# A change to a kernel

A Trainium2 kernel in raw Bass. Each change is traced through the code before it is run; then its result is given, and at the end why.

## The inputs

From the reference program:

~~~python
D_MODEL = 1024
BATCH = 1
SEQ = 1024
DEPTH = 1
DEC_BATCH = 8
DEC_SEQ = 4
PAST_LEN = 2048
PAGE_SIZE = 128
H_A = 8
DH_A = 64
W_A = H_A * DH_A
Q_BLOCK = 128
H_B = 8
DH_B = 64
W_B = H_B * DH_B
DECAY_LORA = 64
AAA_LORA = 64
GATE_LORA = 128
GN_EPS = 64e-5
N_GROUPS = 4
EXPERTS_PER_GROUP = 8
N_EXPERTS = N_GROUPS * EXPERTS_PER_GROUP
TOP_K_IN_GROUP = 2
D_EXPERT = 256
ROUTE_BLOCK = 256
NORM_EPS = 1e-6
FOX_COLS = 3 * W_A + H_A
RW_COLS = 3 * W_B + DECAY_LORA + AAA_LORA + GATE_LORA
GATE_COLS = 2 * D_MODEL
IN_COLS = FOX_COLS + RW_COLS + GATE_COLS
FOX_SPLITS = (W_A, 2 * W_A, 3 * W_A)
RW_SPLITS = (W_B, 2 * W_B, 3 * W_B, 3 * W_B + DECAY_LORA, 3 * W_B + DECAY_LORA + AAA_LORA)
kernel_name = "fox_rwkv7_hier_moe_step"
~~~

The reference program's inputs, by name, type and shape:

~~~text
x_prompt: float32 [1, 1024, 1024]
x_sample: float32 [8, 4, 1024]
cache_k: float32 [1, 160, 128, 8, 64]
cache_v: float32 [1, 160, 128, 8, 64]
cache_logf: float32 [1, 160, 128, 8]
page_table: int32 [8, 16]
state_wkv: float32 [1, 8, 8, 64, 64]
state_shift: float32 [1, 8, 1792]
norm_mix: float32 [1, 1024]
w_in: float32 [1, 1024, 5384]
b_f: float32 [1, 8]
mu_rw: float32 [1, 1792]
w0: float32 [1, 512]
w2: float32 [1, 64, 512]
a0: float32 [1, 512]
a2: float32 [1, 64, 512]
g2: float32 [1, 128, 512]
k_k: float32 [1, 512]
k_a: float32 [1, 512]
r_k: float32 [1, 8, 64]
lnx_w: float32 [1, 512]
lnx_b: float32 [1, 512]
p_a: float32 [1, 512, 1024]
p_b: float32 [1, 512, 1024]
w_o: float32 [1, 1024, 1024]
norm_ffn: float32 [1, 1024]
w_grp: float32 [1, 1024, 4]
w_exp: float32 [1, 1024, 32]
we_gate: float32 [1, 32, 1024, 256]
we_up: float32 [1, 32, 1024, 256]
we_down: float32 [1, 32, 256, 1024]
norm_final: float32 [1024]
~~~

## The kernel

This version passes the check below. Parts that the changes do not touch are left out, as marked.

~~~python
from contextlib import ExitStack, contextmanager
from itertools import accumulate
import numpy as np
import concourse.bass as bass
from concourse import mybir
P = 128
D = 1024
KD = D // P
SEQ, NB, TS = 1024, 8, 4
NS = NB * TS
NT = SEQ + NS
TT = SEQ // P
NTT = TT + 1
# ... lines 14 to 16 left out
NPG = PAST // PAGE
NE, GR, EPG, DE = 32, 4, 8, 256
R = 96
EARLY = 2
# ... lines 21 to 39 left out
F32, BF16, I32 = mybir.dt.float32, mybir.dt.bfloat16, mybir.dt.int32
ALU, ACT = mybir.AluOpType, mybir.ActivationFunctionType
X = mybir.AxisListType.X
ds = bass.ds
# ... lines 44 to 50 left out
LEVELS = [1, 2, 4, 8, 16, 32]
def shape_constants():
# ... lines 53 to 79 left out
    out["expert_id"] = np.broadcast_to(np.arange(NE, dtype=np.float32)[None, :], (P, NE))
    out["is_sample"] = (np.arange(P) < NS).astype(np.float32)[:, None]
    out["beyond"] = np.where(np.arange(P) < NS, 0.0, 1e7).astype(np.float32)[:, None]
    out["token"] = (np.arange(NTT)[None, :] * P + np.arange(P)[:, None]).astype(np.float32)
    return out
CONSTS = shape_constants()
CONST_AT, _n = {}, 0
for _name, _a in CONSTS.items():
    CONST_AT[_name] = (_n, _n + _a.shape[1])
    _n += _a.shape[1]
NCONST = _n
class Shared:
    pass
class Steps:
    def __init__(self, sem):
        self.sem, self.n = sem, 0
    def done(self, ins):
        ins.then_inc(self.sem, 1)
        self.n = self.n + 1
    def settle(self, eng):
        eng.wait_ge(self.sem, self.n)
    def then(self, eng, ins):
        self.done(ins)
        self.settle(eng)
def build(nc, a, upto=99):
    with ExitStack() as ctx:
        e = Shared()
        e.nc, e.a, e.ctx = nc, a, ctx
        e.sems = {}
        def sem(name):
            if name not in e.sems:
                e.sems[name] = nc.alloc_semaphore(name=name)
            return e.sems[name]
        e.sem = sem
# ... lines 114 to 119 stand in the diff
        e.causalb = e.sb("causalb", [P, P], BF16)
        e.ones = e.sb("ones", [P, SEQ])
        e.eps = e.sb("eps", [P, 2])
        e.v = lambda name: e.vec[:, VEC_AT[name][0]:VEC_AT[name][1]]
        e.c = lambda name: e.const[:, CONST_AT[name][0]:CONST_AT[name][1]]
        e.c_rows = nc.dram_tensor("c_rows", (H, SEQ), F32, kind="Internal").ap()
        dram = lambda name, shape, dt=F32: nc.dram_tensor(name, shape, dt, kind="Internal").ap()
        e.CAP = NT
        e.table_d = dram("expert_table", (NE * e.CAP, 4), I32)
        e.gate_d = dram("gate_rows", (2 * KD + HP, P, NT))
        e.xn_d = dram("xn_rows", (P, KD, NT))
        e.lf_d = dram("lf_rows", (H, NB * PAST))
        e.h_d, e.y2_d = dram("h_rows", (NTT * P, D)), dram("y2", (2 * NT, D))
        rows = e.sb("rows", [P, (KD + HP) * NT])
        e.xnT = rows[:, 0:KD * NT].rearrange("p (k n) -> p k n", k=KD)
        e.oaT = rows[:, KD * NT:].rearrange("p (k n) -> p k n", k=HP)
        e.x1 = rows[:, 0:NTT * D].rearrange("p (t d) -> p t d", t=NTT)
        e.beside_x1 = rows[:, NTT * D:]
        for n, stage in enumerate(STAGES):
            if n <= upto:
                stage(e)
            if len(e.sems) > 100:
                nc.clear_and_free_semaphores(list(e.sems.values()))
                nc.all_engine_barrier()
                e.sems.clear()
@contextmanager
def memory(e):
    with ExitStack() as ctx:
        sb = lambda name, shape, dt=F32: ctx.enter_context(e.nc.sbuf_tensor(name, shape, dt))
        ps = lambda name, shape, dt=F32: ctx.enter_context(e.nc.psum_tensor(name, shape, dt))
        yield sb, ps
def pairs(eng, count, body):
    with eng.Fori(0, count // 2) as i:
        for b in range(2):
            body(2 * i + b, i, b)
    if count % 2:
        body(count - 1, count // 2, 0)
TILE_ORDER = (7, 0, 6, 1, 5, 2, 4, 3)
PAGES_KEPT, PAGES_OVER_XN = 10, 16
RING = PAGES_KEPT + PAGES_OVER_XN
SLOT = 8
BG = 4
CHUNKS = NPG // 2
SLOTS = [x for _g in range(NB // BG) for x in ([("keys", _g, _n) for _n in range(CHUNKS)] + [("first", _g, 0)]
                                              + [("values", _g, _n) for _n in range(CHUNKS)])]
def stage_fox(e):
    nc, a, sem = e.nc, e.a, e.sem
    N3 = NT // 3
    st = e.steps["dve"]
    UNITS_A = [(p, t) for p in range(HP) for t in TILE_ORDER]
    NU = len(UNITS_A)
    vec_loaded, const_loaded, table_loaded = sem("vec_loaded"), sem("const_loaded"), sem("table_loaded")
    x_loaded = [sem(f"x_loaded{k}") for k in range(KD)]
    w_loaded = [sem(f"qk_w_loaded{b}") for b in range(4)]
    wf_loaded, wv_loaded, spilled = sem("wf_loaded"), sem("wv_loaded"), sem("xn_spilled")
    ones_set, masks_set = sem("ones_set"), sem("masks_set")
    squared, sq_added, xg_even, xg_odd = sem("x_squared"), sem("x_sq_added"), sem("xg_even"), sem("xg_odd")
    sums_made, std_ready, spread_set, rs_turned = sem("x_sums"), sem("x_std"), sem("rs_spread"), sem("rs_turned")
    rb_act, rb_dve, xn_ready = sem("rb_act"), sem("rb_dve"), sem("xn_ready")
    made, qk_act, qk_dve = sem("qk_made"), sem("qk_act"), sem("qk_dve")
# ... lines 180 to 197 left out
    with memory(e) as (sb, ps), nc.Block() as block:
# ... lines 199 to 201 left out
        table, index = sb("table", [P, NB * NPG], I32), sb("page_index", [P, NB * NPG], I32)
        column, rms = sb("page_column", [P, 1], I32), sb("rms", [P, 2, NTT])
# ... lines 204 to 255 left out
        def slots_of(u):
            double = (TT + 1, 2 * TT + 1)
            first = u + sum(x < u for x in double)
            return range(first, first + 1 + (u in double))
        def prob_side(g, c):
            return 9 * g + c
        @block.sync
        def _(sp):
# ... lines 264 to 270 left out
            for j in range(4, 2 * HP):
                sp.wait_ge(made, j - 3)
# ... lines 273 to 277 left out
            def load_page(i):
                n = sp.value_load(table[0:1, entry(i):entry(i) + 1], min_val=0, max_val=a["cache_v"].shape[0] - 1)
# ... lines 280 to 323 left out
        @block.gpsimd
        def _(pool):
            pages_of = lambda cache: cache.rearrange("n p h d -> (n p) (h d)") if len(cache.shape) == 4 else cache.rearrange("n p x -> (n p) x")
            rows = a["cache_v"].shape[0] * PAGE
            def fetch(out, source, column):
                return pool.indirect_dma_start(out=out, out_offset=None, in_=source,
                                               in_offset=bass.IndirectOffsetOnAxis(ap=index[:, column:column + 1], axis=0),
                                               bounds_check=rows - 1, oob_is_err=False)
# ... lines 332 to 336 left out
            pool.dma_start(table[:], a["page_table"].to_broadcast([P, NB * NPG])).then_inc(table_loaded, 16)
# ... lines 338 to 340 left out
            pool.indirect_dma_start(out=lf.rearrange("p h t -> p (h t)"), out_offset=None,
                                    in_=a["cache_lfT"].rearrange("n h t -> n (h t)"),
                                    in_offset=bass.IndirectOffsetOnAxis(ap=column[:, 0:1], axis=0),
                                    bounds_check=a["cache_lfT"].shape[0] - 1, oob_is_err=False).then_inc(lf_loaded, 16)
# ... lines 345 to 347 left out
            pool.tensor_scalar(index[:], table[:], float(PAGE), e.c("token")[:, 0:1], ALU.mult, ALU.add).then_inc(index_set, 1)
# ... lines 349 to 357 left out
            for x in range(len(SLOTS)):
                kind, g, n = SLOTS[x]
                if kind != "first":
                    first = RING + page_slot(g, kind, n) * SLOT
                    for i in range(first + 1, min(first + SLOT, NB * NPG * 2), 2):
                        load_page(i)
        @block.tensor
        def _(pe):
# ... lines 366 to 377 left out
            project(0, xg, range(KD)).then_inc(made, 1)
# ... lines 379 to 393 left out
            project(1, xg, range(4, KD)).then_inc(made, 1)
            for j in range(2, 2 * HP):
# ... lines 396 to 399 left out
                project(j, e.xnT, range(KD)).then_inc(made, 1)
# ... lines 401 to 576 left out
            def slot(x):
# ... lines 578 to 580 left out
                elif kind == "first":
# ... lines 582 to 595 left out
        @block.scalar
        def _(act):
# ... lines 598 to 609 left out
            act.activation(std[:, 0:TT], fa[:, 1, 500:500 + TT], ACT.Sqrt, scale=1.0 / D, bias=e.eps[:, 0:1])
            act.activation(std[0:NS, TT:NTT], fa[0:NS, 1, 500 + TT:501 + TT], ACT.Sqrt, scale=1.0 / D,
# ... lines 612 to 614 left out
            for j in range(2, 2 * HP):
                act.wait_ge(made, j + 1)
# ... lines 617 to 664 left out
        @block.vector
        def _(dve):
# ... lines 667 to 694 left out
            def keep_raw(j):
                dve.wait_ge(made, j + 1)
# ... lines 697 to 702 left out
            for j in range(2, 2 * HP):
                dve.wait_ge(made, j + 1)
# ... lines 705 to 820 left out
            def slot(x):
# ... lines 822 to 824 left out
                elif kind == "first":
# ... lines 826 to 848 left out
def stage_rwkv_front(e):
    nc, a, sem = e.nc, e.a, e.sem
    e.obT = e.sb("obT", [P, HP, NT])
    e.sample, e.sample_decay = e.sb("sample_cols", [P, 22, NS]), e.sb("sample_decay", [P, HP, NB])
    e.rw_mem = e.ctx.enter_context(ExitStack())
    rw = lambda name, shape: e.rw_mem.enter_context(nc.sbuf_tensor(name, shape, F32))
# ... lines 855 to 860 left out
    made, kept = sem("rw_made"), sem("rw_kept")
# ... lines 862 to 873 left out
    with memory(e) as (sb, ps), nc.Block() as block:
# ... lines 875 to 885 left out
        @block.sync
        def _(sp):
# ... lines 888 to 892 left out
            for n in range(2, len(ORDER)):
                sp.wait_ge(made, 2 * (n - 1))
# ... lines 895 to 898 left out
        @block.tensor
        def _(pe):
# ... lines 901 to 904 left out
            for u in range(NU):
# ... lines 906 to 917 left out
                mm.then_inc(made, 1)
# ... lines 919 to 940 left out
        @block.scalar
        def _(act):
            for u in range(NU):
                n, half = divmod(u, 2)
                act.wait_ge(made, u + 1)
# ... lines 946 to 973 left out
                if u - 2 in at_s:
                    p = at_s[u - 2]
                    t1 = t1s[p % 2]
                    act.wait_ge(cum_ready, p + 1)
                    act.activation(t2[:], t3[:], ACT.Exp, scale=-1.0).then_inc(exps, 1)
                    act.activation(t1[:], t1[:], ACT.Exp)
# ... lines 980 to 985 left out
        @block.vector
        def _(dve):
# ... lines 988 to 1012 left out
            for p in range(HP):
                r, k = e.rho[:, p], e.gamma[:, p]
                t1 = t1s[p % 2]
# ... lines 1016 to 1026 left out
                st.then(dve, dve.tensor_tensor(e.beta[:, p], e.alpha[:, p], t1[:], ALU.mult))
                st.then(dve, dve.tensor_scalar(t1[:], t1[:], 1.0, e.v("k_a")[:, p:p + 1], ALU.subtract, ALU.mult))
                st.then(dve, dve.scalar_tensor_tensor(k, t1[:], 1.0, k, ALU.add, ALU.mult))
# ... lines 1030 to 1032 left out
                dve.tensor_tensor(t1[:, m], t3[:, m], t0[:, m], ALU.subtract).then_inc(cum_ready, 1)
# ... lines 1034 to 1039 left out
                dve.tensor_tensor(e.alpha[:, p, m], e.alpha[:, p, m], t1[:, m], ALU.mult)
# ... lines 1041 to 1050 left out
def stage_rwkv_scan(e):
    nc, a, sem = e.nc, e.a, e.sem
# ... lines 1053 to 1060 left out
    NL = len(LEVELS) - 1
    with memory(e) as (sb, ps), nc.Block() as block:
# ... lines 1063 to 1066 left out
        lt, ltm = sb("lt", [P, HP, C]), sb("ltm", [P, NL, HP, C])
# ... lines 1068 to 1090 left out
        @block.sync
# ... lines 1092 to 1107 left out
        @block.gpsimd
# ... lines 1109 to 1111 left out
        @block.tensor
        def _(pe):
# ... lines 1114 to 1143 left out
            def grams(c):
                at = slice(c * C, c * C + C)
                after(pe, q["kept_tok"], 2 * c)
                after(pe, q["t_upd"], NL * c)
# ... lines 1148 to 1160 left out
            def level_y(c, l):
# ... lines 1162 to 1164 left out
                after(pe, q["t_upd"], c * NL + l)
                each(lambda p, hs: ypv[hs, p], lambda p, hs: ltm[hs, l, p], lambda p, hs: tl[hs, p]).then_inc(q["made_y"], 1)
            def level_z(c, b, l):
                if l == 0:
                    pe.wait_ge(q["kept_v"], c + 1)
                pe.wait_ge(q["kept_y"], c * NL + l + 1)
                if l < NL - 1:
# ... lines 1172 to 1182 left out
            def u(c, b):
                pe.wait_ge(q["kept_x"], c + 1)
                pe.wait_ge(q["t_upd"], NL * (c + 1))
# ... lines 1186 to 1248 left out
        @block.scalar
        def _(act):
# ... lines 1251 to 1260 left out
            for c in range(NCH + 1):
                b, m = c % 2, c - 1
                A, B = c < NCH, c > 0
                def keep_y(l):
                    act.wait_ge(q["made_y"], c * NL + l + 1)
# ... lines 1266 to 1301 left out
        @block.vector
        def _(dve):
            dve.memset(state[:], 0.0).then_inc(q["state_ready"], 1)
            def prepare(c, b):
# ... lines 1306 to 1316 left out
                for l in range(NL):
# ... lines 1318 to 1323 left out
            def update(c, b, l):
                n = c * NL + l
# ... lines 1326 to 1328 left out
                if l < NL - 1:
# ... lines 1330 to 1382 left out
def stage_mix(e):
    nc, a, sem = e.nc, e.a, e.sem
    st = e.steps["dve"]
    e.rw_mem.close()
    e.count = e.sb("count", [1, NE + 1], I32)
    e.mix_mem = e.ctx.enter_context(ExitStack())
    e.late = e.mix_mem.enter_context(nc.sbuf_tensor("late", [P, KD * (NT + D + GR + NE)], F32))
    e.mixedT = e.late[:, 0:KD * NT].rearrange("p (k n) -> p k n", k=KD)
    e.wo = e.late[:, KD * NT:KD * (NT + D)].rearrange("p (k n) -> p k n", k=KD)
    e.wr = e.late[:, KD * (NT + D):].rearrange("p (k n) -> p k n", k=KD)
# ... lines 1393 to 1396 left out
    made, gated, summed, used = sem("mix_made"), sem("mix_gated"), sem("mix_summed"), sem("mix_used")
# ... lines 1398 to 1408 left out
    with memory(e) as (sb, ps), nc.Block() as block:
# ... lines 1410 to 1413 left out
        empty = sb("empty", [P, NE * e.CAP // P * 4], I32)
# ... lines 1415 to 1434 left out
        @block.sync
        def _(sp):
            for r in range(2 * KD):
# ... lines 1438 to 1450 left out
                if r == 3:
                    sp.wait_ge(table_zero, 1)
                    sp.dma_start(e.table_d.rearrange("(p n) c -> p (n c)", p=P), empty[:]).then_inc(table_set, 16)
# ... lines 1454 to 1458 left out
        @block.gpsimd
        def _(pool):
            pool.memset(empty[:], 1 << 24).then_inc(table_zero, 1)
        @block.tensor
        def _(pe):
            def product(n, weights, src):
# ... lines 1465 to 1469 left out
                mm.then_inc(made, 1)
# ... lines 1471 to 1551 left out
        @block.scalar
# ... lines 1553 to 1560 left out
        @block.vector
        def _(dve):
# ... lines 1563 to 1625 left out
            def branch_a(n):
                j, at = n // 2, n % 2 * HN
                dve.wait_ge(gated, j + 1)
                dve.wait_ge(made, n + 1)
                dve.tensor_tensor(e.mixedT[:, j, at:at + HN], gate[:, j % 2, at:at + HN], banks[n % NBK][:],
                                  ALU.mult).then_inc(used, 1)
            def branch_b(n):
# ... lines 1633 to 1635 left out
                dve.wait_ge(made, n + 1)
# ... lines 1637 to 1660 left out
                if n == 14:
                    keep_o()
                    add_state(0)
                if n == 15:
                    add_state(1)
            mixed_s = e.mixedT[:, :, SEQ:NT]
            dve.wait_ge(sample_made, 1)
            dve.wait_ge(gated, KD)
            st.then(dve, dve.tensor_tensor(mixed_s, gs[:, 0:KD], sp_bank[:, 0], ALU.mult))
            for n in range(2 * KD, 4 * KD):
                branch_b(n)
                if n == 2 * KD:
                    centre()
                if n in (2 * KD + 1, 2 * KD + 2):
                    add_state(n - 2 * KD + 1)
                if n == 2 * KD + 8:
                    finish()
            dve.wait_ge(sample_made, 2)
            dve.wait_ge(gated, 2 * KD)
            ps_s = part[:, 0, 0:KD * NS].rearrange("p (j n) -> p j n", j=KD)
            dve.wait_ge(summed, 2 * KD)
            st.then(dve, dve.tensor_tensor(ps_s, gs[:, KD:], sp_bank[:, 1], ALU.mult))
            st.then(dve, dve.tensor_tensor(mixed_s, mixed_s, ps_s, ALU.add))
def stage_out_and_route(e):
    nc, a, sem = e.nc, e.a, e.sem
    st = e.steps["dve"]
    x_loaded = [sem(f"xr_loaded{b}") for b in range(3)]
    made, added, sq, std, rstd = sem("wo_made"), sem("x1_added"), sem("x1_sq"), sem("x1_std"), sem("x1_rstd")
    h_ready, h_stored, h_turned, hT_ready, logits_made, logits_kept = (
        sem("h_ready"), [sem(f"h_stored{b}") for b in range(2)], sem("h_turned"), sem("hT_ready"), sem("logits_made"), sem("logits_kept"))
    r_exp_in, r_exped, r_exp2_in, r_exped2, m_ready, ranked = (sem("r_exp_in"), sem("r_exped"), sem("r_exp2_in"),
                                                              sem("r_exped2"), sem("r_m_ready"), sem("r_ranked"))
    ent_ready, scattered, w_early = sem("ent_ready"), sem("scattered"), sem("moe_w_early")
# ... lines 1694 to 1699 stand in the diff
        spare = e.obT[:].rearrange("p h n -> p (h n)")
        hx = spare[:, 0:2 * D].rearrange("p (b n) -> p b n", b=2)
        hT = spare[:, 2 * D:4 * D].rearrange("p (b k n) -> p b k n", b=2, k=KD)
        junk = e.beside_x1[:, 0:D]
        stat = sb("h_stat", [P, 3, NTT])
        lg = sb("logits", [P, NTT, GR + NE])
        n9 = lambda name, k=NE: sb(f"r_{name}", [P, NTT, k])
        gd, eq, ohg, bias4 = n9("gd", GR), n9("eq", GR), n9("ohg", GR), n9("bias4", GR)
        el, cand, o1, o2, both, tmp = (n9(x) for x in "el cand o1 o2 both tmp".split())
        prev = sb("r_prev", [P, NTT + 1, NE])
        s = sb("r_small", [P, 16, NTT])
        slot = sb("slot", [P, NTT, 2], I32)
        ent = sb("ent", [P, NTT, 2, 4], I32)
        total = sb("r_total", [P, NE + 1])
        xp = [ps(f"x1_p{b}", [P, 2, 512]) for b in range(2)]
        hp = ps("h_p", [P, KD, P])
        lp = ps("lg_p", [P, 512])
        rp = ps("rank_p", [P, 512])
        @block.sync
        def _(sp):
            for b in range(3):
                sp.dma_start(e.x1[:, 3 * b:3 * b + 3], a["x"][3 * b * P:(3 * b + 3) * P, :].rearrange("(t p) d -> p t d", p=P)
                             ).then_inc(x_loaded[b], 16)
            for u in range(EARLY):
                sp.dma_start(e.wgu_early[:, u], a["we_gu"][u]).then_inc(w_early, 16)
                sp.dma_start(e.wd_early[:, u], a["we_down"][u]).then_inc(w_early, 16)
# ... lines 1726 to 1731 stand in the diff
            def out(t, part):
                n = min(P, NT - t * P)
                if part == 0 and t >= 2:
                    pe.wait_ge(added, t - 1)
                for k in range(part * KD // 2, (part + 1) * KD // 2):
                    for c in range(2):
                        mm = pe.matmul(xp[t % 2][0:n, c], e.mixedT[:, k, t * P:t * P + n], wo[:, k, c * 512:(c + 1) * 512],
                                       start=(k == 0), stop=(k == KD - 1))
                if part == 1:
                    mm.then_inc(made, 1)
            def turn(t):
                pe.wait_ge(h_ready, t + 1)
                if t:
                    pe.wait_ge(hT_ready, t)
                for k in range(KD):
                    mm = pe.transpose(hp[:, k], hx[:, t % 2, k * P:(k + 1) * P], e.c("ident"))
                mm.then_inc(h_turned, 1)
            def logits(t):
                pe.wait_ge(hT_ready, t + 1)
                if t:
                    pe.wait_ge(logits_kept, t)
                for k in range(KD):
                    mm = pe.matmul(lp[:, 0:GR + NE], hT[:, t % 2, k], wr[:, k], start=(k == 0), stop=(k == KD - 1))
                mm.then_inc(logits_made, 1)
            def rank(i):
                t0, t1 = BATCHES[i]
                at = slice(t0 * NE, t1 * NE)
                pe.wait_ge(m_ready, i + 1)
                pe.matmul(rp[:, at], e.c("before"), both[:, t0:t1].rearrange("p t e -> p (t e)"), start=True, stop=False)
                mm = pe.matmul(rp[:, at], e.ones[:, 0:P], prev[:, t0:t1].rearrange("p t e -> p (t e)"), start=False, stop=True)
                if t1 == NTT:
                    mm = pe.matmul(rp[:, 480:480 + NE], e.ones[:, 0:P], prev[:, NTT], start=True, stop=True)
                mm.then_inc(ranked, 1)
            out(0, 0)
            out(0, 1)
            for t in range(NTT):
                if t + 1 < NTT:
                    out(t + 1, 0)
                turn(t)
                if t + 1 < NTT:
                    out(t + 1, 1)
                logits(t)
                if t == NTT - 2:
                    rank(0)
            rank(1)
        @block.scalar
        def _(act):
            def exps(i):
                t0, t1 = BATCHES[i]
                act.wait_ge(r_exp_in, i + 1)
                act.activation(gd[:, t0:t1], gd[:, t0:t1], ACT.Exp).then_inc(r_exped, 1)
                act.wait_ge(r_exp2_in, i + 1)
                act.activation(s[:, 8, t0:t1], s[:, 7, t0:t1], ACT.Exp).then_inc(r_exped2, 1)
            for t in range(NTT):
                act.wait_ge(added, t + 1)
                act.activation(junk, e.x1[:, t], ACT.Square, accum_out=stat[:, 0, t:t + 1]).then_inc(sq, 1)
                act.wait_ge(sq, t + 1)
                act.activation(stat[:, 1, t:t + 1], stat[:, 0, t:t + 1], ACT.Sqrt, scale=1.0 / D,
                               bias=e.eps[:, 0:1]).then_inc(std, 1)
                if t == NTT - 2:
                    exps(0)
            exps(1)
# ... lines 1794 to 1799 stand in the diff
                        pool.indirect_dma_start(out=e.table_d, out_offset=bass.IndirectOffsetOnAxis(ap=slot[:, t, j:j + 1], axis=0),
# ... lines 1801 to 1809 stand in the diff
                st.done(dve.tensor_copy(ent[:, :, j, 0], e.c("token")))
                st.done(dve.tensor_copy(ent[:, :, j, 3], e.c("token")))
                do(dve.tensor_scalar(s[:, 13 + j], e.c("token"), 2.0, float(j), ALU.mult, ALU.add))
                st.done(dve.tensor_copy(ent[:, :, j, 1], s[:, 13 + j]))
            do(dve.memset(prev[:, 0], 0.0))
            def add(t):
                n = min(P, NT - t * P)
                dve.wait_ge(x_loaded[t // 3], 16)
                dve.wait_ge(made, t + 1)
                dve.tensor_tensor(e.x1[0:n, t], e.x1[0:n, t], xp[t % 2][0:n].rearrange("p c n -> p (c n)"),
                                  ALU.add).then_inc(added, 1)
            def norm(t):
                dve.wait_ge(std, t + 1)
                dve.reciprocal(stat[:, 2, t:t + 1], stat[:, 1, t:t + 1]).then_inc(rstd, 1)
                dve.wait_ge(rstd, t + 1)
                if t >= 2:
                    dve.wait_ge(h_stored[t % 2], 16 * (t // 2))
                dve.tensor_scalar(hx[:, t % 2], e.x1[:, t], stat[:, 2, t:t + 1], None, ALU.mult).then_inc(h_ready, 1)
                dve.wait_ge(h_turned, t + 1)
                dve.tensor_tensor(hT[:, t % 2], hp[:], e.v("norm_ffn").unsqueeze(2).to_broadcast([P, KD, P]),
                                  ALU.mult).then_inc(hT_ready, 1)
            def keep_logits(t):
                dve.wait_ge(logits_made, t + 1)
                dve.tensor_copy(lg[:, t], lp[:, 0:GR + NE]).then_inc(logits_kept, 1)
            def choose_group(i):
                t0, t1 = BATCHES[i]
                n, b = t1 - t0, slice(t0, t1)
                G, E = lg[:, b, 0:GR], lg[:, b, GR:]
                w4 = lambda x: x.unsqueeze(2).to_broadcast([P, n, GR])
                by_group = lambda x: x.rearrange("p t (g k) -> p (t g) k", g=GR)
                wide = lambda x: x.rearrange("p t g -> p (t g)").unsqueeze(2).to_broadcast([P, n * GR, EPG])
                dve.wait_ge(logits_kept, t1)
                do(dve.reduce_max(s[:, 0, b], G, X))
                dve.tensor_tensor(gd[:, b], G, w4(s[:, 0, b]), ALU.subtract).then_inc(r_exp_in, 1)
# ... lines 1844 to 1850 left out
                do(dve.tensor_tensor(by_group(el[:, b]), by_group(el[:, b]), wide(ohg[:, b]), ALU.mult))
                do(dve.tensor_tensor(by_group(el[:, b]), by_group(el[:, b]), wide(bias4[:, b]), ALU.add))
            def first_largest(i, at, onehot):
                t0, t1 = BATCHES[i]
                n, b = t1 - t0, slice(t0, t1)
                w32 = lambda x: x.unsqueeze(2).to_broadcast([P, n, NE])
                do(dve.reduce_max(s[:, at, b], el[:, b], X))
                do(dve.tensor_tensor(cand[:, b], el[:, b], w32(s[:, at, b]), ALU.is_equal))
                do(dve.scalar_tensor_tensor(cand[:, b], cand[:, b], -99.0, e.c("expert_id").unsqueeze(1).to_broadcast([P, n, NE]),
# ... lines 1860 to 1862 left out
            def choose_experts(i):
                t0, t1 = BATCHES[i]
                b = slice(t0, t1)
# ... lines 1866 to 1869 left out
                if t1 == NTT:
# ... lines 1871 to 1874 left out
                for t in range(t0, t1):
# ... lines 1876 to 1878 left out
            def weigh(i):
# ... lines 1880 to 1888 left out
                for j, at in enumerate((4, 6)):
                    st.done(dve.tensor_copy(ent[:, b, j, 2].bitcast(F32), s[:, 9 + j, b]))
                    do(dve.tensor_scalar(s[:, at, b], s[:, at, b], 99.0, float(e.CAP), ALU.add, ALU.mult))
            def place(i):
                t0, t1 = BATCHES[i]
                b, last = slice(t0, t1), slice(NTT - 1, NTT)
                rank = rp[:, t0 * NE:t1 * NE].rearrange("p (t e) -> p t e", t=t1 - t0)
                dve.wait_ge(ranked, i + 1)
                for j, (o, at) in enumerate(((o1, 4), (o2, 6))):
                    do(dve.tensor_tensor(tmp[:, b], o[:, b], rank, ALU.mult))
                    do(dve.reduce_sum(s[:, 11 + j, b], tmp[:, b], X))
                    do(dve.tensor_tensor(s[:, 11 + j, b], s[:, 11 + j, b], s[:, at, b], ALU.add))
                    if t1 == NTT:
                        do(dve.scalar_tensor_tensor(s[:, 11 + j, last], s[:, 11 + j, last], e.c("is_sample"), e.c("beyond"),
                                                    ALU.mult, ALU.add))
                    do(dve.tensor_copy(slot[:, b, j], s[:, 11 + j, b]))
                st.settle(dve)
                dve.sem_inc(ent_ready, 1)
            add(0)
            for t in range(NTT):
                norm(t)
                if t + 1 < NTT:
                    add(t + 1)
                keep_logits(t)
                if t == NTT - 4:
                    choose_group(0)
                if t == NTT - 3:
                    choose_experts(0)
                if t == NTT - 2:
                    weigh(0)
                    place(0)
            choose_group(1)
            choose_experts(1)
            weigh(1)
            place(1)
            do(dve.tensor_copy(total[:, 0:NE], rp[:, 480:480 + NE]))
            do(dve.reduce_max(total[:, NE:NE + 1], total[:, 0:NE], X))
            do(dve.tensor_copy(e.count[:], total[0:1, :]))
def stage_moe(e):
    nc, a, sem = e.nc, e.a, e.sem
# ... lines 1929 to 1949 stand in the diff
                      for x in range(2))
        aT = sb("moe_aT", [P, 2, 2, P])
        hp, yp = ps("moe_hp", [P, 2, 512]), ps("moe_yp", [P, 2, 512])
        gu = [ps(f"moe_gu{b}", [P, 512]) for b in range(2)]
        ap = ps("moe_ap", [P, 512])
        half = KD // 2
        def after(eng, s, v):
            if v > 0:
                eng.wait_ge(s, v)
        def load_gate_up(sp, u, ex):
            sp.dma_start(wgu[u], a["we_gu"][ex]).then_inc(gu_loaded[u], 16)
        def load_down(sp, u, ex):
            sp.dma_start(wd[u], a["we_down"][ex]).then_inc(wd_loaded[u], 16)
        def gather(pool, out, token, done):
            pool.indirect_dma_start(out=out, out_offset=None, in_=e.h_d, in_offset=bass.IndirectOffsetOnAxis(ap=token, axis=0),
                                    bounds_check=NT - 1, oob_is_err=False).then_inc(done, 16)
        def scatter(pool, src, row, done):
            pool.indirect_dma_start(out=e.y2_d, out_offset=bass.IndirectOffsetOnAxis(ap=row, axis=0), in_=src, in_offset=None,
                                    bounds_check=2 * NT - 1, oob_is_err=False).then_inc(done, 16)
        def turn_tokens(pe, src, n, done):
            for k in range(KD):
                mm = pe.transpose(hp[:, k // half, k % half * P:k % half * P + n], src[0:n, k * P:(k + 1) * P], e.c("ident")[0:n, 0:n])
            mm.then_inc(done, 1)
        def gate_up(pe, d, pieces, k):
            for at, n, u in pieces:
                mm = pe.matmul(gu[d][at:at + n, :], hT[:, d, k, at:at + n], wgu[u][:, k, :], start=(k == 0), stop=(k == KD - 1))
            return mm
        def turn_act(pe, d, n, done):
            for k in range(2):
                mm = pe.transpose(ap[:, k * P:k * P + n], act[0:n, d, k * P:(k + 1) * P], e.c("ident")[0:n, 0:n])
            mm.then_inc(done, 1)
        def down(pe, d, pieces, done):
            for c in range(2):
                for k in range(2):
                    for at, n, u in pieces:
                        mm = pe.matmul(yp[at:at + n, c], aT[:, d, k, at:at + n], wd[u][:, k, c * 512:(c + 1) * 512],
                                       start=(k == 0), stop=(k == 1))
            mm.then_inc(done, 1)
        def low_half(eng, d, n, done):
            for k in range(half):
                ins = eng.activation(hT[:, d, k, 0:n], hp[:, 0, k * P:k * P + n], ACT.Copy, scale=e.v("norm_ffn")[:, k:k + 1])
            ins.then_inc(done, 1)
        def high_half(eng, d, n, done):
            gain = e.v("norm_ffn")[:, half:].unsqueeze(2).to_broadcast([P, half, n])
            eng.tensor_tensor(hT[:, d, half:, 0:n], hp[:, 1].rearrange("p (k n) -> p k n", n=P)[:, :, 0:n], gain,
                              ALU.mult).then_inc(done, 1)
        def more_rounds(eng, body):
            longest = eng.value_load(e.count[0:1, NE:NE + 1], min_val=0, max_val=NT)
            with eng.If(longest > R):
                with eng.Fori(1, e.CAP // R) as r:
                    with eng.Fori(0, NE) as ex:
                        body(r * NE + ex - NE, ex, r)
        MORE = ((0, 32, 0), (32, 32, 0), (64, 32, 0))
        weight = lambda t: ent[:, t, 2:3].bitcast(F32)
# ... lines 2004 to 2021 stand in the diff
                    sp.wait_ge(made_gu, t + u + 1)
                    load_gate_up(sp, u, 4 * g + u)
                    sp.wait_ge(made_y, t + u + 1)
                    load_down(sp, u, 4 * g + u)
                sp.wait_ge(made_gu, t + 3)
                for u in range(2, 4):
                    load_gate_up(sp, u, 4 * g + u)
                sp.wait_ge(made_y, t + 3)
                for u in range(2, 4):
                    load_down(sp, u, 4 * g + u)
            def body(m, ex, r):
                sp.wait_ge(more["gathered"], 16 * m + 16)
                sp.dma_start(wgu[0], a["we_gu"][ds(ex, 1)].squeeze(0)).then_inc(more["loaded"], 16)
                sp.dma_start(wd[0], a["we_down"][ds(ex, 1)].squeeze(0)).then_inc(more["loaded"], 16)
# ... lines 2036 to 2046 stand in the diff
                    gather(pool, hx[:, t % NW], ent[:, t + NW, 0:1], gathered[t % NW])
                pool.wait_ge(y_act, t + 1)
                pool.wait_ge(y_dve, t + 1)
                scatter(pool, y[:, t % NW], ent[:, t, 1:2], scattered[t % NW])
            for u in range(NW):
                pool.wait_ge(scattered[u], 16 * (TILES // NW))
            def body(m, ex, r):
                pool.dma_start(more_ent[:], e.table_d[ds(ex * e.CAP + r * R, R), :]).then_inc(more["ent"], 16)
                pool.wait_ge(more["ent"], 16 * m + 16)
                pool.sem_inc(more["go"], 1)
                gather(pool, hx[0:R, 0], more_ent[:, 0:1], more["gathered"])
                pool.wait_ge(more["y_act"], m + 1)
                pool.wait_ge(more["y_dve"], m + 1)
                pool.sem_inc(more["go"], 1)
                scatter(pool, y[0:R, 0], more_ent[:, 1:2], more["scattered"])
                pool.wait_ge(more["scattered"], 16 * m + 16)
                pool.sem_inc(more["go"], 1)
            more_rounds(pool, body)
        @block.tensor
        def _(pe):
            def turn(t):
                pe.wait_ge(gathered[t % NW], 16 * (t // NW + 1))
                after(pe, hT_act, t)
                after(pe, hT_dve, t)
                turn_tokens(pe, hx[:, t % NW], P, turned)
            def products(t, ks):
                for k in ks:
                    if k == 0:
                        pe.wait_ge(hT_act, t + 1)
                        pe.wait_ge(hT_dve, t + 1)
                        after(pe, acted, t - 1)
                        for u in sorted({u for _, _, u in PIECES[t % 3]}):
                            after(pe, gu_loaded[u], 16 * (t // 3 + (u >= EARLY)))
# ... lines 2080 to 2086 left out
            def result(t):
# ... lines 2088 to 2090 left out
                for u in sorted({u for _, _, u in PIECES[t % 3]}):
                    after(pe, wd_loaded[u], 16 * (t // 3 + (u >= EARLY)))
                down(pe, t % 2, PIECES[t % 3], made_y)
            turn(0)
            for t in range(TILES):
# ... lines 2096 to 2102 left out
                if t + 1 < TILES:
                    turn(t + 1)
                products(t, (6, 7))
            turned_act(TILES - 1)
            result(TILES - 1)
            def body(m, ex, r):
                pe.wait_ge(more["gathered"], 16 * m + 16)
                turn_tokens(pe, hx[:, 0], R, more["turned"])
                pe.wait_ge(more["loaded"], 32 * m + 32)
                pe.wait_ge(more["hT_act"], m + 1)
                pe.wait_ge(more["hT_dve"], m + 1)
# ... lines 2114 to 2117 left out
                turn_act(pe, 0, R, more["a_turned"])
# ... lines 2119 to 2121 left out
        @block.scalar
        def _(act_e):
            def low(t):
                act_e.wait_ge(turned, t + 1)
                after(act_e, made_gu, t - 1)
                low_half(act_e, t % 2, P, hT_act)
            def out(t):
                act_e.wait_ge(made_y, t + 1)
                after(act_e, scattered[t % NW], 16 * (t // NW))
                act_e.activation(y[:, t % NW, 0:512], yp[:, 0], ACT.Copy, scale=weight(t)).then_inc(y_act, 1)
            low(0)
            for t in range(TILES):
                if t:
                    out(t - 1)
                if t + 1 < TILES:
# ... lines 2137 to 2139 left out
                act_e.activation(act_g[:, t % 2], gu[t % 2][:, 0:DE], ACT.Silu).then_inc(silu, 1)
            out(TILES - 1)
            def body(m, ex, r):
                act_e.wait_ge(more["turned"], m + 1)
                low_half(act_e, 0, R, more["hT_act"])
                act_e.wait_ge(more["made_gu"], m + 1)
                act_e.activation(act_g[0:R, 0], gu[0][0:R, 0:DE], ACT.Silu).then_inc(more["silu"], 1)
                act_e.wait_ge(more["made_y"], m + 1)
                act_e.activation(y[0:R, 0, 0:512], yp[0:R, 0], ACT.Copy, scale=more_weight).then_inc(more["y_act"], 1)
            more_rounds(act_e, body)
        @block.vector
        def _(dve):
            def high(t):
                dve.wait_ge(turned, t + 1)
                after(dve, made_gu, t - 1)
                high_half(dve, t % 2, P, hT_dve)
# ... lines 2156 to 2159 left out
            def out(t):
                dve.wait_ge(made_y, t + 1)
                after(dve, scattered[t % NW], 16 * (t // NW))
                dve.tensor_scalar(y[:, t % NW, 512:D], yp[:, 1], weight(t), None, ALU.mult).then_inc(y_dve, 1)
            high(0)
            for t in range(TILES):
# ... lines 2166 to 2168 left out
                if t + 1 < TILES:
# ... lines 2170 to 2172 left out
                dve.tensor_tensor(act[:, t % 2], act_g[:, t % 2], gu[t % 2][:, DE:2 * DE], ALU.mult).then_inc(acted, 1)
            keep_turned(TILES - 1)
            out(TILES - 1)
            def body(m, ex, r):
                dve.wait_ge(more["turned"], m + 1)
                high_half(dve, 0, R, more["hT_dve"])
                dve.wait_ge(more["silu"], m + 1)
                dve.tensor_tensor(act[0:R, 0], act_g[0:R, 0], gu[0][0:R, DE:2 * DE], ALU.mult).then_inc(more["acted"], 1)
                dve.wait_ge(more["a_turned"], m + 1)
                dve.tensor_copy(aT[:, 0, :, 0:R], ap[:, 0:2 * P].rearrange("p (k n) -> p k n", k=2)[:, :, 0:R]).then_inc(more["aT_ready"], 1)
                dve.wait_ge(more["made_y"], m + 1)
                dve.tensor_scalar(y[0:R, 0, 512:D], yp[0:R, 1], more_weight, None, ALU.mult).then_inc(more["y_dve"], 1)
            more_rounds(dve, body)
def stage_final(e):
    nc, a, sem = e.nc, e.a, e.sem
    NBUF = 4
    e.moe_w.close()
# ... lines 2190 to 2193 left out
    with memory(e) as (sb, ps), nc.Block() as block:
        y2 = sb("y2_tile", [P, NBUF, 2 * D])
        gain, junk = sb("gain", [P, D]), sb("f_junk", [P, D])
        out = sb("y_out", [P, 2, D])
        stat = sb("f_stat", [P, 3, NTT])
        @block.sync
        def _(sp):
            sp.dma_start(gain[:], a["norm_final"].to_broadcast([P, D])).then_inc(gain_loaded, 16)
# ... lines 2202 to 2206 left out
        @block.gpsimd
# ... lines 2208 to 2214 left out
        @block.scalar
        def _(act):
            for t in range(NTT):
# ... lines 2218 to 2221 left out
                act.activation(stat[0:n, 1, t:t + 1], stat[0:n, 0, t:t + 1], ACT.Sqrt, scale=1.0 / D,
                               bias=e.eps[0:n, 0:1]).then_inc(std, 1)
        @block.vector
        def _(dve):
            dve.wait_ge(gain_loaded, 16)
            def add(t):
                n = min(P, NT - t * P)
                dve.wait_ge(loaded[t % NBUF], 16 * (t // NBUF + 1))
                dve.tensor_tensor(e.x1[0:n, t], e.x1[0:n, t], y2[0:n, t % NBUF, 0:D], ALU.add).then_inc(sum1, 1)
                dve.wait_ge(sum1, t + 1)
                dve.tensor_tensor(e.x1[0:n, t], e.x1[0:n, t], y2[0:n, t % NBUF, D:], ALU.add).then_inc(sum2, 1)
# ... lines 2233 to 2244 left out
STAGES = [stage_fox, stage_rwkv_front, stage_rwkv_scan,
          stage_mix, stage_out_and_route, stage_moe, stage_final]
def layout(inputs):
    f = {n: np.asarray(v) for n, v in inputs.items()}
    a = {}
    a["x"] = np.concatenate([f["x_prompt"].reshape(SEQ, D), f["x_sample"].reshape(NS, D),
                             np.zeros((P - NS, D), np.float32)])
# ... lines 2252 to 2262 left out
        at = VEC_AT[name][0]
# ... lines 2264 to 2281 left out
    a["norm_final"] = f["norm_final"].reshape(1, D)
    a["w_route"] = np.ascontiguousarray(np.concatenate([f["w_grp"][0], f["w_exp"][0]], 1)
                                        .reshape(KD, P, GR + NE).transpose(1, 0, 2))
    gu = np.concatenate([f["we_gate"][0], f["we_up"][0]], 2)
    a["we_gu"] = np.ascontiguousarray(gu.reshape(NE, KD, P, 2 * DE).transpose(0, 2, 1, 3))
    a["we_down"] = np.ascontiguousarray(f["we_down"][0].reshape(NE, 2, P, D).transpose(0, 2, 1, 3))
    return a
OUTS = {
    "y": [NTT * P, D], "k_out": [NT, W], "v_out": [NT, W], "logf_out": [NT, H],
# ... lines 2291 to 2300 left out
def kernel(**inputs):
# ... lines 2302 to 2316 left out
    return (y[:SEQ].reshape(1, SEQ, D), y[SEQ:NT].reshape(NB, TS, D), kp, vp, fp,
            state, shift[0].reshape(1, 1, RW), ks, vs, fs,
            sample_state, shift[1:].reshape(1, NB, RW))
~~~

## The check

Each version is built for the chip and then run in the instruction-level simulator with its race detector on. The run must end, and the outputs must be finite and agree with the reference within bounds. A version can fail by a data race, a semaphore race, a deadlock, NaN or inf, wrong values, a read of memory that it has not written, or a refusal by the build. The simulator fills memory that was never written with NaN and refuses most reads of bytes that still belong to an earlier tile.

## Change 1, to the kernel above

~~~diff
--- before.py
+++ after.py
@@ -114,6 +114,8 @@
         e.sb = lambda name, shape, dt=F32: ctx.enter_context(nc.sbuf_tensor(name, shape, dt))
         e.steps = {n: Steps(ctx.enter_context(nc.semaphore(f"{n}_steps"))) for n in ("dve", "act", "pool", "pe")}
         e.xn_back = [ctx.enter_context(nc.semaphore(f"xn_back{b}")) for b in range(4)]
+        kept_sems = lambda name, n: [ctx.enter_context(nc.semaphore(f"moe_{name}{b}")) for b in range(n)]
+        e.gathered, e.gu_loaded, e.wd_loaded = (kept_sems(name, 4) for name in ("gathered", "gu_loaded", "wd_loaded"))
         e.vec = e.sb("vec", [P, NVEC])
         e.const = e.sb("const", [P, NCONST])
         e.identb = e.sb("identb", [P, P], BF16)
@@ -1694,6 +1696,12 @@
     e.moe_w = e.ctx.enter_context(ExitStack())
     kept = lambda name, shape: e.moe_w.enter_context(nc.sbuf_tensor(name, shape, F32))
     e.wgu_early, e.wd_early = kept("wgu", [P, EARLY, KD, 2 * DE]), kept("wd", [P, EARLY, 2, D])
+    e.ent = e.moe_w.enter_context(nc.sbuf_tensor("moe_ent", [P, NE * R // P, 4], I32))
+    NL = 4 - EARLY
+    e.hx = e.late[:, NL * 6 * D:NL * 6 * D + 4 * D].rearrange("p (u n) -> p u n", u=4)
+    e.wgu_late = e.late[:, 0:NL * KD * 2 * DE].rearrange("p (u k n) -> p u k n", u=NL, k=KD)
+    e.wd_late = e.late[:, NL * KD * 2 * DE:NL * 6 * D].rearrange("p (u k n) -> p u k n", u=NL, k=2)
+    own_loaded, own_zero = sem("moe_ent_loaded"), sem("moe_hx_zero")
     BATCHES = ((0, 6), (6, NTT))
     with memory(e) as (sb, ps), nc.Block() as block:
         wo, wr = e.wo, e.wr
@@ -1726,6 +1734,11 @@
             for t in range(NTT):
                 sp.wait_ge(h_ready, t + 1)
                 sp.dma_start(e.h_d[t * P:(t + 1) * P, :], hx[:, t % 2]).then_inc(h_stored[t % 2], 16)
+            sp.wait_ge(made, NTT)
+            for u in range(NL):
+                sp.dma_start(e.wgu_late[:, u], a["we_gu"][EARLY + u]).then_inc(e.gu_loaded[EARLY + u], 16)
+            for u in range(NL):
+                sp.dma_start(e.wd_late[:, u], a["we_down"][EARLY + u]).then_inc(e.wd_loaded[EARLY + u], 16)
             sp.wait_ge(w_early, 32 * EARLY)
         @block.tensor
         def _(pe):
@@ -1794,6 +1807,9 @@
         @block.gpsimd
         def _(pool):
             for i, (t0, t1) in enumerate(BATCHES):
+                if t1 == NTT:
+                    pool.wait_ge(made, NTT)
+                    pool.memset(e.hx[:], 0.0).then_inc(own_zero, 1)
                 pool.wait_ge(ent_ready, i + 1)
                 for t in range(t0, t1):
                     for j in range(2):
@@ -1801,9 +1817,19 @@
                                                 in_=ent[:, t, j], in_offset=None, bounds_check=NE * e.CAP - 1,
                                                 oob_is_err=False).then_inc(scattered, 16)
             pool.wait_ge(scattered, 16 * 2 * NTT)
+            table = e.table_d.rearrange("(g x c) k -> c x g k", x=4, c=e.CAP)
+            by_group = e.ent[:].rearrange("p (g i) k -> p g i k", i=3)
+            for i, at, n, x, first in ((0, 0, R, 0, 0), (0, 96, 32, 1, 0), (1, 0, 64, 1, 32), (1, 64, 64, 2, 0), (2, 0, 32, 2, 64),
+                                       (2, 32, R, 3, 0)):
+                pool.dma_start(by_group[at:at + n, :, i, :], table[first:first + n, x]).then_inc(own_loaded, 16)
             for b in range(2):
                 pool.wait_ge(h_stored[b], 16 * ((NTT + 1 - b) // 2))
-        @block.vector
+            pool.wait_ge(own_zero, 1)
+            pool.wait_ge(own_loaded, 16 * 6)
+            for u in range(4):
+                pool.indirect_dma_start(out=e.hx[:, u], out_offset=None, in_=e.h_d,
+                                        in_offset=bass.IndirectOffsetOnAxis(ap=e.ent[:, u, 0:1], axis=0),
+                                        bounds_check=NT - 1, oob_is_err=False).then_inc(e.gathered[u], 16)
         def _(dve):
             do = lambda ins: st.then(dve, ins)
             for j in range(2):
@@ -1929,21 +1955,18 @@
     NW, NG, TILES = 4, NE // 4, NE * R // P
     PIECES = (((0, 32, 0), (32, 32, 0), (64, 32, 0), (96, 32, 1)), ((0, 64, 1), (64, 64, 2)),
               ((0, 32, 2), (32, 32, 3), (64, 32, 3), (96, 32, 3)))
-    gathered, scattered = ([sem(f"moe_{n}{b}") for b in range(NW)] for n in ("gathered", "scattered"))
-    gu_loaded, wd_loaded = ([sem(f"moe_{n}{b}") for b in range(NW)] for n in ("gu_loaded", "wd_loaded"))
-    ent_loaded, zero, turned, hT_act, hT_dve = (sem(f"moe_{n}") for n in ("ent_loaded", "zero", "turned", "hT_act", "hT_dve"))
+    scattered = [sem(f"moe_scattered{b}") for b in range(NW)]
+    gathered, gu_loaded, wd_loaded = e.gathered, e.gu_loaded, e.wd_loaded
+    turned, hT_act, hT_dve = (sem(f"moe_{n}") for n in ("turned", "hT_act", "hT_dve"))
     made_gu, silu, acted, a_turned, aT_ready = (sem(f"moe_{n}") for n in ("made_gu", "silu", "acted", "a_turned", "aT_ready"))
     made_y, y_act, y_dve = sem("moe_made_y"), sem("moe_y_act"), sem("moe_y_dve")
     more = {n: sem(f"more_{n}") for n in ("ent gathered loaded turned hT_act hT_dve made_gu silu acted a_turned aT_ready "
                                           "made_y y_act y_dve scattered go").split()}
     with memory(e) as (sb, ps), nc.Block() as block:
-        NL = NW - EARLY
-        wgu_late = e.late[:, 0:NL * KD * 2 * DE].rearrange("p (u k n) -> p u k n", u=NL, k=KD)
-        wd_late = e.late[:, NL * KD * 2 * DE:NL * 6 * D].rearrange("p (u k n) -> p u k n", u=NL, k=2)
+        NL, wgu_late, wd_late = NW - EARLY, e.wgu_late, e.wd_late
         wgu = [e.wgu_early[:, u] for u in range(EARLY)] + [wgu_late[:, u] for u in range(NL)]
         wd = [e.wd_early[:, u] for u in range(EARLY)] + [wd_late[:, u] for u in range(NL)]
-        ent, more_ent = sb("moe_ent", [P, TILES, 4], I32), sb("moe_more_ent", [R, 4], I32)
-        hx = e.late[:, NL * 6 * D:NL * 6 * D + NW * D].rearrange("p (u n) -> p u n", u=NW)
+        ent, hx, more_ent = e.ent, e.hx, sb("moe_more_ent", [R, 4], I32)
         y = e.obT[:].rearrange("p h n -> p (h n)")[:, 0:NW * D].rearrange("p (u n) -> p u n", u=NW)
         hT = e.beside_x1[:, 0:2 * D].rearrange("p (d k n) -> p d k n", d=2, k=KD)
         act_g, act = (e.beside_x1[:, 2 * D + x * 2 * DE:2 * D + (x + 1) * 2 * DE].rearrange("p (d n) -> p d n", d=2)
@@ -2004,18 +2027,6 @@
         more_weight = more_ent[:, 2:3].bitcast(F32)
         @block.sync
         def _(sp):
-            table = e.table_d.rearrange("(g x c) k -> c x g k", x=4, c=e.CAP)
-            by_group = ent[:].rearrange("p (g i) k -> p g i k", i=3)
-            for i, at, n, x, first in ((0, 0, R, 0, 0), (0, 96, 32, 1, 0), (1, 0, 64, 1, 32), (1, 64, 64, 2, 0), (2, 0, 32, 2, 64),
-                                       (2, 32, R, 3, 0)):
-                sp.dma_start(by_group[at:at + n, :, i, :], table[first:first + n, x]).then_inc(ent_loaded, 16)
-            load_gate_up(sp, EARLY, EARLY)
-            sp.wait_ge(gathered[0], 16)
-            sp.wait_ge(gathered[1], 16)
-            for u in range(EARLY + 1, NW):
-                load_gate_up(sp, u, u)
-            for u in range(EARLY, NW):
-                load_down(sp, u, u)
             for g in range(1, NG):
                 t = 3 * (g - 1)
                 for u in range(2):
@@ -2036,11 +2047,6 @@
             more_rounds(sp, body)
         @block.gpsimd
         def _(pool):
-            pool.memset(hx[:], 0.0).then_inc(zero, 1)
-            pool.wait_ge(zero, 1)
-            pool.wait_ge(ent_loaded, 16 * 6)
-            for t in range(NW):
-                gather(pool, hx[:, t], ent[:, t, 0:1], gathered[t])
             for t in range(TILES):
                 if t + NW < TILES:
                     pool.wait_ge(turned, t + 1)
~~~

### Trace

1. The hunks in order.
- build: adds `kept_sems` and twelve permanent semaphores, `e.gathered`, `e.gu_loaded`, `e.wd_loaded`, four each.
- stage_out_and_route, head: adds `e.ent` ([P, 24, 4] I32) in `e.moe_w`, the views `e.hx`, `e.wgu_late`, `e.wd_late` of `e.late`, and semaphores `own_loaded`, `own_zero`.
- Its sync body: waits `made` for NTT, then loads late weights into `e.late`.
- Its gpsimd body, first hunk: before batch 1, waits `made` for NTT and clears `e.hx`.
- Its gpsimd body, second hunk: six table loads into `e.ent`, two waits, four gathers into `e.hx`. The same hunk deletes the line `@block.vector` above `def _(dve):`.
- stage_moe, head: the names now come from `e`.
- stage_moe, sync: the table loads and first late weight loads go, with the waits on `gathered[0]` and `gathered[1]`.
- stage_moe, gpsimd: the memset, its wait, the `ent_loaded` wait and the first four gathers go.

2. Semaphores in build. Are the names still unique and living long enough? `moe_gathered0` to `moe_wd_loaded3` are entered on `ctx` once, and stage_moe no longer asks `sem()` for them. They are not in `e.sems`, so the `clear_and_free_semaphores` between stages leaves their counts alone. The count 16 raised in one stage is therefore still there in the next. The line `gathered, gu_loaded, wd_loaded = e.gathered, e.gu_loaded, e.wd_loaded` closes this.

3. The views of `e.late`. With NL = 2, `e.wgu_late` takes columns 0 to 8192, `e.wd_late` 8192 to 12288 and `e.hx` 12288 to 16384. `e.mixedT` has columns 0 to 8448, `e.wo` 8448 to 16640, and `e.wr` begins at 16640. Does `e.hx` touch the router weights, which `logits` still reads after the last `out`? It ends at 16384, which is 256 columns short of `e.wr`, so it does not. Everything overwritten belongs to `mixedT` and `wo`, which only `out` reads here.

4. Do the overwrites wait for the last read of `mixedT` and `wo`? `out(t, 1)` ends in `mm.then_inc(made, 1)`, once per tile, so `made` is 9 when tile 8's matmul is complete. The Trainium skill states that matmuls complete in program order and that an increment attached to the engine instruction fires on its completion. Both `sp.wait_ge(made, NTT)` and `pool.wait_ge(made, NTT)` come before the writes. The order holds, provided `made` can reach 9. That depends on the other engines and is taken up in step 7.

5. The table loads and gathers. `table_d` is read after `pool.wait_ge(scattered, 16 * 2 * NTT)`, which covers all 18 scatters. The six pieces cover rows 0 to 128 of i = 0 (96 + 32), i = 1 (64 + 64) and i = 2 (32 + 96), so every row of `e.ent` is written. The gathers follow `own_loaded` at 96, `own_zero` at 1, and `h_stored` at 16 * 5 and 16 * 4. Nine stores split 5 and 4 over the two buffers, so these counts are exact. GpSimd works in SBUF only, and the DMAs stay out of PSUM. As operands and as counts, these lines are consistent.

6. The deleted line. The hunk header gives 9 old lines and 19 new ones. Eight context lines and eleven added lines make 19, so the removal of `@block.vector` is a real part of the change and not a display slip. After it, the text reads: the gather loop inside `def _(pool):`, then `def _(dve):` at the indentation of the stage's other bodies, with no decorator. Is the body still emitted by another route? Each engine body in the file is handed to the block by its decorator, `@block.sync`, `@block.tensor`, `@block.scalar` and so on. Here `def _(dve):` only binds the name `_` to a function. The printed lines of the stage never call `_`, and the next statement at the outer level is `def stage_moe(e):`. Python accepts the text, so there is no syntax refusal. The Vector body of stage_out_and_route is not emitted at all.

7. What the missing body leaves undone. It held the only printed increments of `added` (`ALU.add).then_inc(added, 1)`), `rstd`, `h_ready`, `hT_ready`, `logits_kept`, `r_exp_in`, and `dve.sem_inc(ent_ready, 1)`. The tensor body and the others by hand:
- Tensor: `out(0, 0)` and `out(0, 1)` run with no wait on `added`, since that wait needs t >= 2, and `made` becomes 1. In the loop at t = 0, `out(1, 0)` runs, then `turn(0)` executes `pe.wait_ge(h_ready, 1)`. `h_ready` stays 0 and the queue stops. `out(1, 1)` is never reached, so `made` stays at 1.
- Scalar: at t = 0 it stands at `act.wait_ge(added, 1)` with `added` at 0.
- Sync: after the x and early weight loads it stands at `sp.wait_ge(h_ready, 1)`.
- GpSimd: batch 0 stands at `pool.wait_ge(ent_ready, 1)` with `ent_ready` at 0.
- Vector: it has nothing to do in this block.
A middle trip, such as t = 4, and the last, t = 8, are never reached. Could another engine raise `h_ready` or `added`? The tensor body raises `made`, `h_turned`, `logits_made` and `ranked`; the scalar body raises `sq`, `std`, `r_exped` and `r_exped2`; neither raises what is missing. Four engines wait on Vector work that does not exist.

8. Does anything fail earlier? Before the stop, the stage loads x into `e.x1`, loads early weights into `e.wgu_early` and `e.wd_early`, and multiplies `mixedT` by `wo` into `xp[0]` and `xp[1]`. These are the same accesses as in the passing kernel, with one reader or writer fewer. The new writes to `e.late` and all gathers stand behind waits that are not met. So no new access of the diff executes before the stop. The growth of this stage's memory is `e.ent`, 24 * 4 * 4 = 384 bytes a partition, which is small.

9. stage_moe, for completeness. `turn(t)` waits `gathered[t % NW]` at 16 * (t // 4 + 1), so tiles 0 to 3 take the moved gathers and tile 4 the next one on slot 0. The late slots expect 16 * (t // 3 + 1), met by the moved loads. The removed waits on `zero` and `ent_loaded` are replaced by `own_zero` and `own_loaded`. The moved parts agree, but this stage is not reached.

10. Weighing. The moved buffers, counts and overlaps close. The one certain fault is the lost `@block.vector`: on every schedule the tensor queue stops at `h_ready` 1, scalar at `added` 1, sync at `h_ready` 1 and gpsimd at `ent_ready` 1. The forecast is a hang in stage_out_and_route, before any output value is formed.

Verdict before the run: it deadlocks (chance of passing: 2 in 100).

### Result

The version deadlocked.

~~~text
DeadlockException: Deadlock detected!
simulate(): machine quiescent with 52 timeline(s) still parked — deadlock:
  core 0 I-14095: parked on SemWait { wait: SyncWait { sync_type: semaphore, id: 128, ant_name: Some("h_ready"), wait_mode: sem_ge_imm, wait_value: Some(1), wait_reg: None }, receive_overhead_ns: 0 }
  core 0 I-14145: parked on SemWait { wait: SyncWait { sync_type: semaphore, id: 128, ant_name: Some("h_ready"), wait_mode: sem_ge_imm, wait_value: Some(1), wait_reg: None }, receive_overhead_ns: 29 }
  core 0 I-14459: parked on SemWait { wait: SyncWait { sync_type: semaphore, id: 124, ant_name: Some("x1_added"), wait_mod
~~~

## Trying a fix

Steps 6 and 7 already found it. Both parked waits on `h_ready` for 1 match step 7's tensor and sync stops; `x1_added`, the semaphore named `added`, fits its scalar stop, though the message is cut before that wait's value. The repair restores `@block.vector`.

~~~diff
--- before.py
+++ after.py
@@ -1831,4 +1831,5 @@
                                         in_offset=bass.IndirectOffsetOnAxis(ap=e.ent[:, u, 0:1], axis=0),
                                         bounds_check=NT - 1, oob_is_err=False).then_inc(e.gathered[u], 16)
+        @block.vector
         def _(dve):
             do = lambda ins: st.then(dve, ins)
~~~

With the decorator back, the Vector body raises `added`, `h_ready`, `hT_ready` and `ent_ready`, so `made` reaches 9 and the moved loads, clear and gathers run. Their waits cover the last reads of `mixedT` and `wo`, and the kept semaphores carry 16 into `stage_moe`. The remaining risk is what the hang hid: transfers still in flight across the block's end. A pass is likely. Chance of passing: 88 in 100.

The patched version passed the check.

The pass confirms that the one lost decorator was the fault, and that the moved loads, clear and gathers run without a reported race or deadlock and give values within bounds. It does not test any hunk alone, and the patched version was not run on a chip. The patch cures the fault: it restores the missing producer, adds no wait and gives up no part of the change. The printed lines show no other body without its decorator. Not every kept semaphore carries 16 into `stage_moe`: only eight of the twelve are raised in this stage, the four of `e.gathered` and the two late ones each of `e.gu_loaded` and `e.wd_loaded`, and the other four stay at 0.

## Why change 1 failed

The rule comes from the code: an engine body is emitted only when its decorator hands it to the block. Before the change, `@block.vector` stood directly above `def _(dve):`, so the block held both the waits on Vector's counts and the instructions that raise them.

A chip would hang too (not run): the debugging page of the Trainium skill names unsatisfiable semaphore waits as a cause of kernel hangs.

The trace in hindsight. Step 6 decided it, by recounting the hunk as 8 context and 11 added lines and so proving the decorator gone; step 7 then gave the waits. The recounts of steps 3 and 5 hold: `e.hx` ends at 16384, below `e.wr` at 16640, and nine stores split 5 and 4. Step 7's gpsimd stop at `ent_ready` does not appear in the part of the message printed. The deadlock settled the doubt of step 8, that nothing fails earlier in the simulator, but left steps 2 to 5 and 9 open, since the moved loads and gathers were never reached. The patched version reaches them and passes with the kept semaphores and the new views unchanged, which bears those steps out in the simulator. Step 9's stage has left-out lines, and the moved loads meet its count for the late slots only in the first three tiles; later counts come from the loop `for g in range(1, NG):`. Step 10's last clause, that the hang comes before any output value is formed, is too wide: it holds for `y`, but the printed lines do not show it for outputs such as `k_out` and `v_out`, and four stages run before the one that hangs.

To carry over. When a change inserts lines at the end of one engine's body, check that the next body's decorator is still there; without it, list the semaphores that only that body raised and find the first wait on each.
